# A change to a kernel

A Trainium2 kernel in Tile. Each change is traced through the code before it is run; then its result is given, and at the end why.

## The inputs

From the reference program:

~~~python
D_MODEL = 2048
BATCH = 1
SEQ = 256
DEPTH = 2
GRID_W = 64
CTX_LEN = 256
GLA_HEADS = 4
GLA_DK = 256
GLA_DV = 256
GLA_KEY_W = GLA_HEADS * GLA_DK
GLA_VAL_W = GLA_HEADS * GLA_DV
GLA_GATE_RANK = 16
GLA_TAU = 16.0
GLA_CHUNK = 64
CONV_W = D_MODEL // 2
CONV_K = 3
POOL_W = D_MODEL
POOL_WINDOWS = (2, 4, 8, 16)
POOL_GROUP = POOL_W // len(POOL_WINDOWS)
E_SIZES = (GLA_KEY_W, GLA_VAL_W, GLA_GATE_RANK, GLA_GATE_RANK, GLA_KEY_W, GLA_VAL_W,
           CONV_W, CONV_W, CONV_W, CONV_W)
E_IN = sum(E_SIZES)
E_STATE_COLS = GLA_KEY_W + GLA_VAL_W + 2 * GLA_GATE_RANK
E_MIX = GLA_VAL_W + CONV_W
O_IN = 2 * POOL_W
LN_EPS = 1e-5
kernel_name = 'hybrid_gla_shortconv_pool_deepnorm_prefix'
_drawn_inputs = setup_inputs
def setup_inputs(seed: int = 0) -> dict:
    key = jax.random.key(seed)
    ks = jax.random.split(key, 20)
    ne = (DEPTH + 1) // 2
    no = DEPTH // 2
    beta = (8.0 * DEPTH) ** -0.25
    def nrm(k, shape, s):
        return jax.random.normal(k, shape, jnp.float32) * s
    return {
        'x': nrm(ks[0], (BATCH, SEQ, D_MODEL), 1.0),
        'c': nrm(ks[1], (BATCH, D_MODEL), 1.0),
        'ctx': nrm(ks[2], (BATCH, CTX_LEN, D_MODEL), 1.0),
        'c_ctx': nrm(ks[3], (D_MODEL,), 1.0),
        'w_ada': nrm(ks[4], (DEPTH, D_MODEL, 3 * D_MODEL), 0.5 * D_MODEL ** -0.5),
        'b_ada': nrm(ks[5], (DEPTH, 3 * D_MODEL), 0.02),
        'ln_g': 1.0 + nrm(ks[6], (DEPTH, D_MODEL), 0.02),
        'ln_b': nrm(ks[7], (DEPTH, D_MODEL), 0.02),
        'w_in_e': nrm(ks[8], (ne, D_MODEL, E_IN), D_MODEL ** -0.5),
        'w_gate_f': nrm(ks[9], (ne, GLA_GATE_RANK, GLA_KEY_W), GLA_GATE_RANK ** -0.5),
        'b_gate_f': nrm(ks[10], (ne, GLA_KEY_W), 0.1),
        'w_gate_b': nrm(ks[11], (ne, GLA_GATE_RANK, GLA_KEY_W), GLA_GATE_RANK ** -0.5),
        'b_gate_b': nrm(ks[12], (ne, GLA_KEY_W), 0.1),
        'gla_norm_w': 1.0 + nrm(ks[13], (ne, GLA_DV), 0.02),
        'conv_w': nrm(ks[14], (ne, CONV_K, CONV_W), CONV_K ** -0.5),
        'w_out_e': nrm(ks[15], (ne, E_MIX, D_MODEL), beta * E_MIX ** -0.5),
        'w_in_o': nrm(ks[16], (no, D_MODEL, O_IN), D_MODEL ** -0.5),
        'w_pool': nrm(ks[17], (no, len(POOL_WINDOWS), POOL_GROUP, POOL_GROUP), POOL_GROUP ** -0.5),
        'pool_scale': 1.0 + nrm(ks[18], (no, POOL_W), 0.02),
        'w_out_o': nrm(ks[19], (no, POOL_W, D_MODEL), beta * POOL_W ** -0.5),
    }
def setup_inputs(seed=0):
    import zlib
    import numpy as np
    out = dict(_drawn_inputs(seed))
    spreads = {}
    factors = {'ctx': 6.51,
     'c_ctx': 8.0,
     'b_ada': 6.833,
     'w_gate_f': 8.0,
     'b_gate_f': 8.0,
     'w_gate_b': 8.0,
     'b_gate_b': 8.0,
     'gla_norm_w': 48.163,
     'pool_scale': 49.293}
    for name, (base, spread) in spreads.items():
        noise = np.random.default_rng([zlib.crc32(name.encode()), seed]).standard_normal(out[name].shape)
        drawn = base * np.exp(spread * noise) if base else spread * noise
        out[name] = jnp.asarray(drawn.astype(out[name].dtype))
    for name, factor in factors.items():
        out[name] = (out[name] * factor).astype(out[name].dtype)
    return out
~~~

## The kernel

This version passes the check below. Parts that the changes do not touch are left out, as marked.

~~~python
import math
from contextlib import ExitStack, contextmanager
import concourse.bass as bass
import concourse.tile as tile
from concourse import mybir
from concourse.masks import make_identity
from concourse._compat import with_exitstack
F32 = mybir.dt.float32
F32R = mybir.dt.float32r
I32 = mybir.dt.int32
AF = mybir.ActivationFunctionType
ALU = mybir.AluOpType
AX = mybir.AxisListType
PSUM = bass.MemoryType.PSUM
P = 128
D = 2048
KT = D // P
SEQ = 256
NSLOT = 31
TAU = 16.0
EPS = 1e-5
ALPHA = math.sqrt(2.0)
ADA_V = 3
ADA_SLOT = None
ADA_PE = ((), ())
HALVES = True
UF_ACT = 1
KRAW = False
GW_AT = 12
ADA_0 = {}
ADA_ORDER = "cgh"
ADA_O = 1
ADA_PRIO = 0
ADA_C = 0.8
ADA_X = 0.4
ADA_1 = 0.55
LA_LOAD = 2
FILLS = {2: [(0, 0, 2)], 4: [(0, 2, 2)], 6: [(0, 4, 2)], 8: [(0, 6, 2)]}
FILL_PRIO = 0
SPLIT_PRIO = 300
SPLIT_PRIO0 = 0
XC_PRIO = 0
SPLIT_0 = 2
ADA_ENG = ("v", "v", "v", "v")
WIDE_E = 2
WIDE_1 = (2, 3)
TILE_1 = 4
PRE_1 = 2
LN_PRIO = 400
WIDE_O = 2
B_V = 4500
B_X = 3000
LA_SPLIT = 1
JG = 4
STAGES = (1, 1, 2, 2, 2, 2, 2, 2, 2)
@with_exitstack
def kernel_body(
    ctx: ExitStack,
    tc: tile.TileContext,
    x: bass.AP,
    c: bass.AP,
    ctx_in: bass.AP,
    c_ctx: bass.AP,
    w_ada: bass.AP,
    b_ada: bass.AP,
    ln_g: bass.AP,
    ln_b: bass.AP,
# ... lines 68 to 80 left out
):
    nc = tc.nc
    names = {}
    def nm(s):
        names[s] = names.get(s, 0) + 1
        return f"{s}_{names[s]}"
    cpool = ctx.enter_context(tc.tile_pool(name="cpool", bufs=1))
    wraw = ctx.enter_context(tc.tile_pool(name="wraw", bufs=4))
    whp = ctx.enter_context(tc.tile_pool(name="whp", bufs=4))
    wlp = ctx.enter_context(tc.tile_pool(name="wlp", bufs=4))
    s4p = ctx.enter_context(tc.tile_pool(name="s4p", bufs=NSLOT))
    accp = ctx.enter_context(tc.tile_pool(name="accp", bufs=4, space=PSUM))
    mpp = ctx.enter_context(tc.tile_pool(name="mpp", bufs=4, space=PSUM))
    @contextmanager
    def prio(offset):
        old = tc.cur_priority
        tc.cur_priority = max(0, old + offset)
        start = tc.cur_priority
        yield
        tc.cur_priority = old + tc.cur_priority - start
    def const(shape, dt, name):
        return cpool.tile(shape, dt, tag=name, name=name)
    def slot(shape, dt=F32, name="s"):
        return s4p.tile(shape, dt, tag="s4", name=nm(name))
    def mp(shape, name="mp"):
        return mpp.tile(shape, F32, tag="mp", name=nm(name))
    def acc_bank(name="acc"):
        return accp.tile([P, 512], F32, tag="acc", name=nm(name))
    def raw_tile(shape, name="raw"):
        return wraw.tile(shape, F32, tag="raw", name=nm(name))
    smp = ctx.enter_context(tc.tile_pool(name="smp", bufs=2))
    def small(shape, name):
        return smp.tile(shape, F32, tag=name, name=nm(name))
    x0, cx0, o0 = x[0], ctx_in[0], out[0]
    ident = const([P, P], F32, "ident")
    make_identity(nc, ident)
    def load_unit(src, k0, nk, n0, nw=512):
        small_ = KRAW and nk * nw <= 1024
        r = slot([P, nk, nw], F32, "kraw") if small_ else raw_tile([P, nk, nw])
        nc.sync.dma_start(
            r, src[k0 * P : (k0 + nk) * P, n0 : n0 + nw].rearrange("(k p) n -> p k n", p=P)
        )
        return r
    def split_unit(r, nk, wide=False):
        parts = []
        for j in range(0, nk, 2):
# ... lines 127 to 129 left out
            else:
                h = whp.tile([P, w, 512], F32R, tag="wh", name=nm("wh"))
                l = wlp.tile([P, w, 512], F32R, tag="wl", name=nm("wl"))
# ... lines 133 to 137 left out
    specs = []
    wide = set()
# ... lines 140 to 142 left out
    def w_ahead(nl, ns):
        top = len(specs)
        while wst["s"] < min(top, wst["u"] + ns):
            w_load(wst["s"] + 1)
            i = wst["s"]
            with prio(-SPLIT_PRIO if n0_done[0] else -SPLIT_PRIO0):
                wparts[i] = split_unit(wraws.pop(i), specs[i][2], i in wide)
            wst["s"] = i + 1
        w_load(min(top, wst["u"] + nl))
    def w_load(n):
        while wst["l"] < n:
            i = wst["l"]
            wraws[i] = load_unit(*specs[i])
            wst["l"] = i + 1
    def w_next(spec, nl=None, ns=None):
        i = wst["u"]
        assert specs[i][1:] == spec[1:], (specs[i], spec)
        w_ahead(1 + (LA_LOAD if nl is None else nl), 1 + (LA_SPLIT if ns is None else ns))
        wst["u"] = i + 1
        return wparts.pop(i)
    def mm3(acc, u, w, start, stop):
        (uh, ul), (wh, wl) = u, w
        nc.tensor.matmul(out=acc, lhsT=uh, rhs=wh, start=start, stop=False)
        nc.tensor.matmul(out=acc, lhsT=uh, rhs=wl, start=False, stop=False)
        nc.tensor.matmul(out=acc, lhsT=ul, rhs=wh, start=False, stop=stop)
# ... lines 168 to 171 left out
    def as_rows(ap1d):
        return ap1d.rearrange("(k p) -> k p", p=P)
    nc.sync.dma_start(crow[0:16, :], as_rows(c[0]))
    nc.scalar.dma_start(crow[16:32, :], as_rows(c_ctx))
    xcs = {}
    def load_xc(k0, n, q=nc.sync):
        w, n0 = n * P, k0 * P
        with prio(-XC_PRIO):
            xc = slot([P, 4, w], F32, "xc")
            q.dma_start(xc[:, 0:2, :], x0[:, n0 : n0 + w].rearrange("(t p) n -> p t n", p=P))
            q.dma_start(xc[:, 2:4, :], cx0[:, n0 : n0 + w].rearrange("(t p) n -> p t n", p=P))
        return xc
    nc.scalar.dma_start(rows0, as_rows(b_ada[0, 0 : 2 * D]))
    xcs[0] = load_xc(0, STAGES[0], nc.scalar)
# ... lines 186 to 199 left out
    pc = mp([P, 32], "pc")
    nc.tensor.transpose(out=pc, in_=crow, identity=ident[:32, :32])
    nc.scalar.activation(sil[:, :, 2:4], pc.rearrange("p (v k) -> p k v", v=2), AF.Silu)
    colT = const([P, 154], F32, "colT")
# ... lines 204 to 209 left out
    def cols_0():
        pc0 = mp([P, 32], "pc0")
        nc.tensor.transpose(out=pc0, in_=rows0, identity=ident[:32, :32])
        nc.vector.tensor_copy(colT[:, 0:32], pc0)
    def cols_1():
        pc1 = mp([P, 122], "pc1")
        nc.tensor.transpose(out=pc1[:, 0:96], in_=rows1, identity=ident[:96, :96])
        nc.tensor.transpose(out=pc1[:, 96:122], in_=rows2, identity=ident[:26, :26])
        nc.vector.tensor_copy(colT[:, 32:154], pc1)
        nc.vector.tensor_scalar(out=nbg, in0=colT[:, 96:112], scalar1=-1.0, scalar2=None, op0=ALU.mult)
    wr_acc = slot([P, 1024], F32, "wr_acc")
    wr = wr_acc[:, 0:512].rearrange("p (k n) -> p k n", n=32)
    r_acc = wr_acc[:, 512:1024]
    nc.gpsimd.dma_start(wr, w_in_e[0][:, D : D + 32].rearrange("(k p) n -> p k n", p=P))
    def mod_rows(k0, n):
        nw = n * P
        ps = mp([P, nw], "ada")
        nk = 2048 // nw
        for half, c0 in ((0, D + k0 * P), (1, k0 * P)):
            for kk in range(0, KT, nk):
                r = load_unit(w_ada[0], kk, nk, c0, nw)
                for j in range(nk):
                    kt = kk + j
                    g = kt % 4
                    nc.tensor.matmul(
                        out=ps[32 * g : 32 * g + 32, :], lhsT=sil[:, kt, 2 - 2 * half : 34 - 2 * half], rhs=r[:, j, :],
                        start=half == 0 and kt < 4, stop=half == 1 and kt >= KT - 4,
                    )
        return ps
    arow_ins = []
    def to_cols(ps, nw):
        n = nw // P
        a = small([P, 512], "arow")
        arow_ins.append(nc.scalar.copy(a[:, :nw], ps))
        pt = mp([P, n, 4], "adaT")
        for q in range(n):
            nc.tensor.matmul(out=pt[:, q, :], lhsT=a[:, q * P : (q + 1) * P], rhs=sel4, start=True, stop=True)
        return pt
    def add_bias(dst, pt, bias, one):
        if one:
            nc.vector.scalar_tensor_tensor(out=dst, in0=pt, scalar=1.0, in1=bias, op0=ALU.add, op1=ALU.add)
        else:
            nc.vector.tensor_tensor(out=dst, in0=pt, in1=bias, op=ALU.add)
    modT = const([P, KT, 4], F32, "modT")
    scT, shT = modT[:, :, 0:2], modT[:, :, 2:4]
    uxh, uxl, uch, ucl = [], [], [], []
    for q in range(4):
        uxh.append(slot([P, 4, SEQ], F32R, "uxh"))
        uxl.append(slot([P, 4, SEQ], F32R, "uxl"))
        uch.append(slot([P, 4, SEQ], F32R, "uch"))
        ucl.append(slot([P, 4, SEQ], F32R, "ucl"))
    def utile(m, kt):
        hs, ls = (uxh, uxl) if m < 2 else (uch, ucl)
        s = slice((m % 2) * P, (m % 2) * P + P)
        return hs[kt // 4][:, kt % 4, s], ls[kt // 4][:, kt % 4, s]
    knat = [slot([P, 1024], F32, "knat") for _ in range(4)]
    W_E, W_P, W_OE, W_OO, W_O = w_in_e[0], w_pool[0], w_out_e[0], w_out_o[0], w_in_o[0]
    k0 = 0
    for n in STAGES:
        for nb in range(2):
            specs.append((W_E, k0, n, nb * 512))
        k0 += n
        for nb, kt, nk in FILLS.get(k0, ()):
            specs.append((W_E, kt, nk, 1024 + nb * 512))
            wide.add(len(specs) - 1)
    def block(src, n0, quads=range(4)):
        for q in quads:
            specs.append((src, 4 * q, 4, n0))
    OE_ORDER = [(nb, (0, 1, 2, 3)) for nb in range(4)]
    OO_ORDER = [(nb, (0, 1, 2, 3)) for nb in range(4)]
    def widen(n):
        wide.update(range(len(specs) - n, len(specs)))
    filled = [[kt + j for f in FILLS.values() for nb, kt, nk in f if nb == n for j in range(nk)] for n in range(2)]
    V_Q = [[q for q in range(4) if 4 * q not in filled[n]] for n in range(2)]
    for nb in range(2):
        block(W_E, 1024 + nb * 512, V_Q[nb])
    for nb in range(2):
        block(W_E, 2080 + nb * 512)
    for nb in range(2):
        block(W_E, 3104 + nb * 512)
    for i in range(2):
        for n0 in (5152, 6176, 7200, 4128):
            block(W_E, n0 + i * 512)
    for nb, qs in OE_ORDER:
        block(W_OE, nb * 512, qs)
    widen(WIDE_E)
    for g in range(4):
        if g == 0:
            wide.update(len(specs) + i for i in WIDE_1)
        block(W_O, g * 512)
        block(W_O, D + g * 512)
        block(W_P[g], 0, (0,))
    for nb, qs in OO_ORDER:
        block(W_OO, nb * 512, qs)
    widen(WIDE_O)
    quad_u = []
    def stage_u(k0, n):
        w, n0 = n * P, k0 * P
        xc = xcs.pop(k0, None)
        if xc is None:
            xc = load_xc(k0, n)
        xs, cs = xc[:, 0:2, :], xc[:, 2:4, :]
        ps = mod_rows(k0, n)
        if k0 == 0:
            cols_0()
        if k0 == 4:
            cols_1()
        if k0 == GW_AT:
            gate_weights()
        pt = to_cols(ps, w)
        ks = slice(k0, k0 + n)
        add_bias(scT[:, ks, :], pt[:, :, 0:2], bT[0][:, 16 + k0 : 16 + k0 + n].unsqueeze(2).to_broadcast([P, n, 2]), True)
        add_bias(shT[:, ks, :], pt[:, :, 2:4], bT[0][:, ks].unsqueeze(2).to_broadcast([P, n, 2]), False)
        for j in range(n):
            kt = k0 + j
            if kt % 2 == 0:
                quad_u.append(slot([P, 2, 512], F32, "u"))
            u = quad_u[-1]
            px = mp([P, 512], "px")
            for t in range(2):
                nc.tensor.transpose(out=px[:, t * P : (t + 1) * P], in_=xs[:, t, j * P : (j + 1) * P], identity=ident)
                nc.tensor.transpose(out=px[:, 256 + t * P : 256 + (t + 1) * P], in_=cs[:, t, j * P : (j + 1) * P], identity=ident)
            ux, uc = u[:, kt % 2, 0:256], u[:, kt % 2, 256:512]
            nc.scalar.activation(ux, px[:, 0:256], AF.Identity, bias=shT[:, kt, 0:1], scale=scT[:, kt, 0:1])
            nc.vector.tensor_scalar(
                out=uc, in0=px[:, 256:512], scalar1=scT[:, kt, 1:2], scalar2=shT[:, kt, 1:2], op0=ALU.mult, op1=ALU.add
            )
            q, i = kt // 4, kt % 4
            nc.scalar.copy(uxh[q][:, i, :], ux)
            nc.scalar.copy(uch[q][:, i, :], uc)
            nc.vector.tensor_tensor(out=uxl[q][:, i, :], in0=ux, in1=uxh[q][:, i, :].bitcast(F32), op=ALU.subtract)
            nc.vector.tensor_tensor(out=ucl[q][:, i, :], in0=uc, in1=uch[q][:, i, :].bitcast(F32), op=ALU.subtract)
            if i == 3:
                pr = mp([P, 512], "pr")
                for g in range(4):
                    kk = kt - 3 + g
                    nc.tensor.matmul(
                        out=pr[32 * g : 32 * g + 32, :], lhsT=wr[:, kk, :], rhs=quad_u[kk // 2][:, kk % 2, :],
                        start=True, stop=True,
                    )
                if q == 0:
                    nc.vector.tensor_copy(r_acc, pr)
                else:
                    nc.vector.tensor_tensor(out=r_acc, in0=pr, in1=r_acc, op=ALU.add)
    def stage_k(k0, n):
        for nb in range(2):
            parts = w_next((W_E, k0, n, nb * 512), 0, 0)
            for m in range(4):
                acc = acc_bank("kacc")
                for j in range(n):
                    mm3(acc, utile(m, k0 + j), parts[j], j == 0, j == n - 1)
                dst = knat[m][:, nb * 512 : (nb + 1) * 512]
                if k0 == 0:
                    nc.scalar.copy(dst, acc)
                else:
                    nc.vector.tensor_tensor(out=dst, in0=acc, in1=dst, op=ALU.add)
    wps = []
    def gate_weights():
        for d, wg in enumerate((w_gate_f, w_gate_b)):
            w0 = slot([96, 1024], F32, "wg")
            nc.vector.memset(w0, 0.0)
            for b in range(3):
                nc.scalar.dma_start(w0[32 * b + 16 * d : 32 * b + 16 * d + 16, :], wg[0])
            wp = slot([96, 1024], F32R, "wp")
            nc.scalar.copy(wp, w0)
            nc.vector.tensor_tensor(out=wp[32:64, :], in0=w0[32:64, :], in1=wp[32:64, :].bitcast(F32), op=ALU.subtract)
            wps.append(wp)
    vnat = []
    def v_fill(nb, kt, nk):
        parts = w_next((W_E, kt, nk, 1024 + nb * 512), 0, 0)
        if not vnat:
            vnat.extend(slot([P, 1024], F32, "vnat") for _ in range(4))
        with prio(FILL_PRIO):
            for m in range(4):
                acc = acc_bank("vfill")
                for j in range(nk):
                    mm3(acc, utile(m, kt + j), parts[j], j == 0, j == nk - 1)
                dst = vnat[m][:, nb * 512 : (nb + 1) * 512]
                if kt == filled[nb][0]:
                    nc.scalar.copy(dst, acc)
                else:
                    nc.vector.tensor_tensor(out=dst, in0=acc, in1=dst, op=ALU.add)
    ones = const([P, P], F32, "ones")
    nc.vector.memset(ones, 1.0)
    scT1 = const([P, KT], F32, "scT1")
    shT1 = const([P, KT], F32, "shT1")
    ada_credit = [0.0, 0.0]
    def ENG(names):
        return names and [{"v": nc.vector, "g": nc.gpsimd}[n] for n in names]
    ada_bg = []
    def pump_ada(n):
        while n > 0 and ada_bg:
            try:
                next(ada_bg[0])
                n -= 1
            except StopIteration:
                ada_bg.pop(0)
    def ada_unit(layer, k0, n0):
        if not ADA_SLOT:
            r = load_unit(w_ada[layer], k0, 4, n0)
            return [r[:, j, :] for j in range(4)]
        q = {"s": nc.sync, "g": nc.gpsimd}[ADA_SLOT]
        parts = []
        for k in (k0, k0 + 2):
            r = slot([P, 2, 512], F32, "araw")
            q.dma_start(r, w_ada[layer][k * P : (k + 2) * P, n0 : n0 + 512].rearrange("(k p) n -> p k n", p=P))
            parts += [r[:, 0, :], r[:, 1, :]]
        return parts
    def ada_acc_gen(layer, n0, hold):
        ps = mp([P, 512], "adl")
        for k0 in range(0, KT, 4):
            r = ada_unit(layer, k0, n0)
            for j in range(4):
                nc.tensor.matmul(
                    out=ps[32 * j : 32 * j + 32, :], lhsT=sil[:, k0 + j, 2:34], rhs=r[j],
                    start=k0 == 0, stop=k0 == KT - 4)
            if k0 < KT - 4:
                yield
        hold.append(ps)
        yield
    gt_done = {}
    def ada_rows_gen(layer, dst, engs):
        for nb in range(4):
            if nb % 2 == 0:
                dst.append(slot([P, 2, 512], F32, "gt"))
            g = dst[nb // 2][:, nb % 2, :]
            n0 = 2 * D + nb * 512
            nc.gpsimd.dma_start(g, b_ada[layer : layer + 1, n0 : n0 + 512].to_broadcast([P, 512]))
            a = small([P, 512], "aacc1")
            for k0 in range(0, KT, 4):
                ada_accum(ada_unit(layer, k0, n0), k0, a, engs)
                if k0 == KT - 4:
                    yield
                    pb = mp([P, 512], "gtb")
                    nc.tensor.matmul(out=pb, lhsT=ones, rhs=a, start=True, stop=True)
                    nc.vector.tensor_tensor(out=g, in0=pb, in1=g, op=ALU.add)
                    gt_done.setdefault(id(dst), set()).add(nb)
                yield
    def ada_accum(r, k0, a, engs):
        e = engs[(k0 // 4) % len(engs)]
        with prio(ADA_PRIO):
            for j in range(4):
                sc = sil[:, k0 + j, 2:3]
                if k0 + j == 0:
                    e.tensor_scalar(out=a, in0=r[j], scalar1=sc, scalar2=None, op0=ALU.mult)
                else:
                    e.scalar_tensor_tensor(out=a, in0=r[j], scalar=sc, in1=a, op0=ALU.mult, op1=ALU.add)
    def ada_cols_gen(layer, n0, dst, bias, one, engs, on_pe=()):
        for nb in range(4):
            ns = slice(4 * nb, 4 * nb + 4)
            if nb in on_pe:
                hold = []
                for _ in ada_acc_gen(layer, n0 + nb * 512, hold):
                    if not hold:
                        yield
                add_bias(dst[:, ns], to_cols(hold[0], 512)[:, :, 0], bias[:, ns], one)
                yield
                continue
            a = small([P, 512], "aacc1")
            for k0 in range(0, KT, 4):
                ada_accum(ada_unit(layer, k0, n0 + nb * 512), k0, a, engs)
                yield
            yield
            pt = mp([P, 4], "adaS")
            for q in range(4):
                nc.tensor.matmul(out=pt[:, q : q + 1], lhsT=a[:, q * P : (q + 1) * P], rhs=ones[:, 0:1], start=True, stop=True)
            add_bias(dst[:, ns], pt, bias[:, ns], one)
    gt0, gt1 = [], []
    jobs = {
        "c": lambda: ada_cols_gen(1, D, scT1, bT[1][:, 16:32], True, ENG(ADA_ENG[0]), ADA_PE[0]),
        "h": lambda: ada_cols_gen(1, 0, shT1, bT[1][:, 0:16], False, ENG(ADA_ENG[1]), ADA_PE[1]),
        "g": lambda: ada_rows_gen(0, gt0, ENG(ADA_ENG[2])),
    }
    ada_bg.extend(jobs[n]() for n in ADA_ORDER)
    prev, k0 = None, 0
    for n in STAGES:
        if prev:
            w_ahead(2, SPLIT_0)
        stage_u(k0, n)
        if prev:
            stage_k(*prev)
            pump_ada(ADA_0.get(sum(prev), 0))
            for f in FILLS.get(sum(prev), ()):
                v_fill(*f)
        elif SPLIT_0:
            with tc.issue_after(arow_ins[0].ins):
                w_ahead(2, 2)
        prev = (k0, n)
        k0 += n
    n0_done[0] = True
    w_ahead(4, 2)
    stage_k(*prev)
    bg = []
    bg_credit = [0.0]
    def pump(budget):
        bg_credit[0] = min(bg_credit[0], 0.0) + budget
        while bg_credit[0] > 0 and bg:
            try:
                bg_credit[0] -= next(bg[0])
            except StopIteration:
                bg.pop(0)
    def drain(gen=None):
        while bg and (gen is None or gen in bg):
            pump(1e9 if gen is None else 1)
    later = []
    def flush():
        now, later[:] = later[:], []
        for f in now:
            f()
    def tick(budget):
        flush()
        pump(budget)
        ada_credit[0] += ada_credit[1]
        pump_ada(int(ada_credit[0]))
        ada_credit[0] -= int(ada_credit[0])
    def gemm(src, n0, quads, ms, getu, accs, first=True, last=True, budget=0.0):
        for qi, q in enumerate(quads):
            parts = w_next((src, 4 * q, 4, n0))
            for j0 in range(0, 4, JG):
                for m in ms:
                    for j in range(j0, j0 + JG):
                        mm3(accs[m], getu(m, 4 * q + j), parts[j],
                            first and qi == 0 and j == 0, last and qi == len(quads) - 1 and j == 3)
            tick(budget)
    def gemm_by_tile(groups, getu, done, budget=0.0, between=None, halves=False):
        units = [(src, n0, q) for src, n0, quads, accs, last in groups for q in quads]
        parts = {}
        for i, (src, n0, q) in enumerate(units):
            parts[n0, q] = w_next((src, 4 * q, 4, n0), LA_LOAD, max(0, min(len(units) - 1 - i, LA_SPLIT)))
        for m in range(2):
            for gi, (src, n0, quads, accs, last) in enumerate(groups):
                cols = [slice(0, 256), slice(256, 512)] if halves and m else [slice(0, 512)]
                if halves and m:
                    accs.append(acc_bank("oacc"))
                for ci, cs in enumerate(cols):
                    for q in quads:
                        for j in range(4):
                            wh, wl = parts[n0, q][j]
                            mm3(accs[m + ci][:, cs], getu(m, 4 * q + j), (wh[:, cs], wl[:, cs]), q == quads[0] and j == 0, last and q == quads[-1] and j == 3)
                    if last:
                        done(m, cs, ci == len(cols) - 1)
            if m == 0 and between:
                between()
        for _ in units:
            tick(budget)
    LEVELS = (1, 2, 4, 8, 16, 32)
    ji = slot([P, 96], I32, "ji")
# ... lines 557 to 560 left out
    nc.vector.tensor_tensor(out=jx, in0=ji, in1=jp, op=ALU.bitwise_xor)
    nc.vector.tensor_scalar(out=jx, in0=jx, scalar1=31, scalar2=None, op0=ALU.bitwise_and)
    jxf = slot([P, 96], F32, "jxf")
    nc.vector.tensor_copy(jxf, jx)
    masks = {}
    for m in LEVELS[:-1]:
        ge = slot([P, 32], F32, "ge")
        nc.vector.tensor_scalar(out=ge, in0=jxf[:, 0:32], scalar1=float(m), scalar2=None, op0=ALU.is_ge)
        masks[m] = const([P, 32], I32, f"mask{m}")
        nc.vector.scalar_tensor_tensor(out=masks[m], in0=jxf[:, 0:32], scalar=float(2 * m), in1=ge, op0=ALU.is_lt, op1=ALU.mult)
    sel = slot([P, 96], F32, "sel")
    nc.vector.tensor_scalar(out=sel, in0=jxf, scalar1=0.0, scalar2=None, op0=ALU.is_equal)
    two_i = const([P, 32], F32, "two_i")
    nc.vector.tensor_scalar(out=two_i, in0=sel[:, 0:32], scalar1=2.0, scalar2=None, op0=ALU.mult)
    rst64 = const([P, 256], F32, "rst64")
    nc.vector.memset(rst64, 1.0)
    nc.vector.memset(rst64[:, ::64], 0.0)
    kTx = [slot([P, 4, SEQ], F32, "kTx") for _ in range(2)]
    kTc = [slot([P, 4, SEQ], F32, "kTc") for _ in range(2)]
    def to_channels(nat, dst, use_act):
        n = len(dst) * 4
        for ct in range(0, n, 2):
            pt = mp([P, 2, SEQ], "nT")
            for i in range(2):
                for t in range(2):
                    nc.tensor.transpose(
                        out=pt[:, i, t * P : (t + 1) * P], in_=nat[t][:, (ct + i) * P : (ct + i + 1) * P], identity=ident
                    )
            d = dst[ct // 4][:, ct % 4 : ct % 4 + 2, :]
            if use_act:
                nc.scalar.copy(d, pt)
            else:
                nc.vector.tensor_copy(d, pt)
            yield 700
    def kt_gen():
        yield from to_channels(knat[0:2], kTx, True)
        yield from to_channels(knat[2:4], kTc, True)
    gates = {}
    def gate_gen():
        pr = mp([96, 512], "rsel")
        nc.tensor.matmul(out=pr, lhsT=sel, rhs=r_acc, start=True, stop=True)
        rp = slot([96, 512], F32R, "rp")
        ins = nc.scalar.copy(rp, pr)
        nc.vector.tensor_tensor(out=rp[64:96, :], in0=pr[64:96, :], in1=rp[64:96, :].bitcast(F32), op=ALU.subtract)
        with tc.issue_after(ins.ins):
            load = nc.scalar.preload_act_table_set("natural_log_exp_and_others")
        yield 2000
        for hp in range(2):
            res = {}
            for d in range(2):
                pt = []
                g = slot([P, 4, SEQ], F32, "G")
                e = slot([P, 4, SEQ], F32, "E")
                for half in range(2):
                    a = slot([P, 2, 512], F32, "ga")
                    for i in range(2):
                        ci = half * 2 + i
                        ct = hp * 4 + ci
                        pz = mp([P, 512], "pz")
                        nc.tensor.matmul(out=pz, lhsT=wps[d][:, ct * P : (ct + 1) * P], rhs=rp, start=True, stop=True)
                        bias, nbias = bgT[d][:, ct : ct + 1], nbg[:, 8 * d + ct : 8 * d + ct + 1]
                        with tc.issue_after(load.ins):
                            nc.scalar.activation(a[:, i, :], pz, AF.Abs, bias=bias, scale=1.0)
                            for dst, sl in ((g, slice(0, 256)), (e, slice(256, 512))):
                                nc.scalar.activation(dst[:, ci, :], pz[:, sl], AF.Relu, bias=nbias, scale=-1.0)
                    nc.scalar.activation(a, a, AF.Exp, scale=-1.0)
                    nc.scalar.activation(a, a, AF.Ln, bias=1.0, scale=1.0)
                    h2 = slice(2 * half, 2 * half + 2)
                    nc.vector.tensor_tensor(out=a[:, :, 0:256], in0=a[:, :, 0:256], in1=g[:, h2, :], op=ALU.add)
                    nc.vector.tensor_tensor(out=a[:, :, 256:512], in0=a[:, :, 256:512], in1=e[:, h2, :], op=ALU.add)
                    pt.append(a)
                    yield 2500
                for half in range(2):
                    xin = pt[half][:, :, 0:256]
                    cin = pt[half][:, :, 256:512]
                    go = g[:, 2 * half : 2 * half + 2, :]
                    eo = e[:, 2 * half : 2 * half + 2, :]
                    for i in range(2):
                        gi, xi, ei, ci = go[:, i, :], xin[:, i, :], eo[:, i, :], cin[:, i, :]
                        one = ones[:, 0:1].to_broadcast([P, 255])
                        if d == 0:
                            nc.vector.tensor_tensor_scan(
                                out=gi, data0=rst64, data1=xi, initial=0.0, op0=ALU.mult, op1=ALU.add)
                            nc.vector.tensor_tensor_scan(
                                out=ei[:, 254::-1], data0=one, data1=ci[:, 255:0:-1], initial=0.0, op0=ALU.mult, op1=ALU.add)
                        else:
                            nc.vector.tensor_tensor_scan(
                                out=gi[:, ::-1], data0=rst64, data1=xi[:, ::-1], initial=0.0, op0=ALU.mult, op1=ALU.add)
                            nc.vector.tensor_tensor_scan(
                                out=ei[:, 1:256], data0=one, data1=ci[:, 0:255], initial=0.0, op0=ALU.mult, op1=ALU.add)
                    ends = eo[:, :, 255:256] if d == 0 else eo[:, :, 0:1]
                    nc.gpsimd.memset(ends, 0.0)
                    yield 1800
                nc.scalar.activation(e, e, AF.Exp, scale=-1.0 / TAU)
                nc.vector.tensor_tensor(out=e, in0=e, in1=kTc[hp], op=ALU.mult)
                res["fb"[d]] = (g, e)
                yield 1200
            gates[hp] = res
    ada_credit[1] = ADA_V
    for _ in kt_gen():
        pass
    if not vnat:
        vnat.extend(slot([P, 1024], F32, "vnat") for _ in range(4))
    gg = gate_gen()
    bg.append(gg)
    for nb in range(2):
        accs = [acc_bank("vacc") for _ in range(4)]
        gemm(W_E, 1024 + nb * 512, V_Q[nb], range(4), utile, accs, budget=B_V)
        for m in range(4):
            dst = vnat[m][:, nb * 512 : (nb + 1) * 512]
            if len(V_Q[nb]) < 4:
                nc.vector.tensor_tensor(out=dst, in0=accs[m], in1=dst, op=ALU.add)
            else:
                nc.scalar.copy(dst, accs[m])
    qT = [slot([P, 4, SEQ], F32, "qT") for _ in range(2)]
    def x_block(n0, evac, budget):
        accs = [acc_bank("xacc") for _ in range(2)]
        gemm(W_E, n0, range(4), range(2), utile, accs, budget=budget)
        for m in range(2):
            evac(m, accs[m])
    ada_credit[1] = ADA_X
    for nb in range(2):
        qn = slot([P, 2, 512], F32, "qn")
        x_block(2080 + nb * 512, lambda m, a: nc.scalar.activation(qn[:, m, :], a, AF.Copy, scale=1.0 / 16.0), B_X)
        later.append(lambda nb=nb, qn=qn: [0 for _ in to_channels([qn[:, 0, :], qn[:, 1, :]], [qT[nb]], True)])
    ybh = [None, None]
    ybl = [None, None]
    gs = {}
    S32 = const([P, 4, 32], F32, "S32")
    def gla_gen(hp):
        gf, kcf = gates[hp]["f"]
        gb, kcb = gates[hp]["b"]
        qt, kt_ = qT[hp], kTx[hp]
        def halves(t, m):
            return t.rearrange("p c (n two m) -> p (c n) two m", two=2, m=m)
        def exps(t):
            nc.scalar.activation(t, t, AF.Exp, scale=-1.0 / TAU)
        def mul(o, a, b):
            nc.vector.tensor_tensor(out=o, in0=a, in1=b, op=ALU.mult)
        def sub(o, a, b):
            nc.vector.tensor_tensor(out=o, in0=a, in1=b, op=ALU.subtract)
        S = slot([P, 4, P], F32, "S")
        def scores(xk, xq, flip=0):
            ps = mp([P, 4, 32], "ps")
            for h in range(2):
                for t in range(2):
                    for ct in range(2):
                        for b in range(4):
                            k0, q0 = t * P + 32 * b, t * P + 32 * (b ^ flip)
                            nc.tensor.matmul(
                                out=ps[32 * b : 32 * b + 32, 2 * h + t, :], lhsT=xk[:, 2 * h + ct, k0 : k0 + 32],
                                rhs=xq[:, 2 * h + ct, q0 : q0 + 32], start=ct == 0, stop=ct == 1)
            return ps
        ps = scores(kt_, qt)
        nc.vector.tensor_tensor(out=S32, in0=ps, in1=two_i.unsqueeze(1).to_broadcast([P, 4, 32]), op=ALU.mult)
        yield 700
        def fill_in(m, xk, xq):
            ps = scores(xk, xq, m // 32)
            if m < 32:
                nc.vector.copy_predicated(out=S32, mask=masks[m].unsqueeze(1).to_broadcast([P, 4, 32]), data=ps)
            else:
                for b in range(4):
                    r = slice(32 * b, 32 * b + 32)
                    f = 32 * (b ^ 1)
                    nc.scalar.copy(S[r, :, f : f + 32], ps[r])
                    nc.scalar.copy(S[r, :, r], S32[r])
        todo = None
        for m in LEVELS:
            g4, b4 = halves(gf, m), halves(gb, m)
# ... lines 730 to 759 left out
        def ch(t):
            return t.rearrange("p c (n t) -> p (c n) t", t=64)
# ... lines 762 to 782 left out
        def scale(t, s, n, w=1):
            sl = t[:, :, 64 * n : 64 * (n + w)]
            mul(sl, sl, s.to_broadcast([P, 4, 64 * w]))
# ... lines 786 to 797 left out
        X = slot([P, 4, P], F32, "X")
# ... lines 799 to 806 left out
        C = slot([P, 4, SEQ], F32, "C")
# ... lines 808 to 851 left out
    def ln_exp_tables():
        with tc.issue_after(last_silu[0].ins):
            return nc.scalar.preload_act_table_set("natural_log_exp_and_others")
    def rsqrt_act(v):
        a, t, y = (small([P, 1], f"ra{n}") for n in "aty")
        nc.scalar.activation(t, v, AF.Ln, bias=eps, scale=1.0)
        nc.scalar.activation(y, t, AF.Exp, scale=-0.5)
        nc.vector.tensor_scalar(out=a, in0=v, scalar1=EPS, scalar2=-0.5, op0=ALU.add, op1=ALU.mult)
        nc.vector.scalar_tensor_tensor(out=t, in0=y, scalar=a, in1=y, op0=ALU.mult, op1=ALU.mult)
        nc.vector.scalar_tensor_tensor(out=y, in0=t, scalar=1.5, in1=y, op0=ALU.add, op1=ALU.mult)
        return y
# ... lines 863 to 869 left out
        for _ in range(3):
# ... lines 871 to 878 left out
    def gb_evac(nb):
        gs[nb] = slot([P, 2, 512], F32, "gs")
        def f(m, a):
            nc.scalar.activation(gs[nb][:, m, :], a, AF.Silu)
        return f
    bg.append(gla_gen(0))
    bg.append(gla_gen(1))
    B = B_X
    for nb in range(2):
# ... lines 888 to 917 left out
        n0 = i * 512
# ... lines 919 to 922 left out
        def silu_evac(m, a):
            last_silu[0] = nc.scalar.activation(g[:, m, :], a, AF.Silu)
        x_block(7200 + n0, silu_evac, B)
        x_block(4128 + n0, lambda m, a: nc.vector.tensor_tensor(out=g[:, m, :], in0=a, in1=g[:, m, :], op=ALU.mult), B)
        later.append(lambda i=i, u=u, g=g: conv(i, u, g))
    drain()
    def ln_blocks(src, order, getu, res, gt, budget, after, before=None, between=None, halves=False):
        rt, accs, seen = {}, {}, {}
        def add(nb, m, cs=slice(0, 512)):
            if nb not in rt:
                rt[nb] = res(nb)
            while ada_bg and not (len(gt) > nb // 2 and nb in gt_done.get(id(gt), ())):
                pump_ada(1)
            t = small([P, 512], "arow")[:, cs]
            nc.vector.tensor_tensor(out=t, in0=accs[nb][m + (cs.start > 0)][:, cs], in1=gt[nb // 2][:, nb % 2, cs], op=ALU.mult)
            r = rt[nb][:, m, cs]
            nc.vector.scalar_tensor_tensor(out=r, in0=r, scalar=ALPHA, in1=t, op0=ALU.mult, op1=ALU.add)
            parts = [r] if not (halves and m) or cs != slice(0, 512) else [r[:, 0:256], r[:, 256:512]]
            for v in parts:
                nc.vector.bn_stats(out=cst[m][:, seen_st[m], :], in_=v)
                seen_st[m] += 1
        def done(m, cs, end):
            with prio(-LN_PRIO if m else 0):
                add(order[-1][0], m, cs)
                if not end:
                    return
                mv = small([P, 2], "mv")
                nc.vector.bn_aggr(out=mv, in_=cst[m][:, 0 : seen_st[m], :])
                after(m, rt, mv[:, 0:1], mv[:, 1:2])
        seen_st = [0, 0]
        for nb, qs in order[:-1]:
# ... lines 954 to 963 left out
        nb, qs = order[-1]
        accs[nb] = [acc_bank("oacc") for _ in range(2)]
# ... lines 966 to 968 left out
    def getu_e(m, kt):
        h, l = (ybh, ybl) if kt < 8 else (yah, yal)
        i = (kt % 8) // 4
        s = slice(m * P, (m + 1) * P)
        return h[i][:, kt % 4, s], l[i][:, kt % 4, s]
    def res0(nb):
        r = slot([P, 2, 512], F32, "xr")
        nc.gpsimd.dma_start(r, x0[:, nb * 512 : (nb + 1) * 512].rearrange("(t p) n -> p t n", p=P))
        return r
# ... lines 978 to 981 left out
    def cols_ab():
        ln_exp_tables()
        pump_ada(1000)
        nc.vector.tensor_tensor(out=A1, in0=lngT, in1=scT1, op=ALU.mult)
        nc.vector.tensor_tensor(out=B1, in0=lnbT, in1=scT1, op=ALU.mult)
        nc.vector.tensor_tensor(out=B1, in0=B1, in1=shT1, op=ALU.add)
# ... lines 988 to 990 left out
        for nb in range(4):
# ... lines 992 to 1009 left out
    def bcast_row(row, nb):
        t = slot([P, 512], F32, "row")
        nc.gpsimd.dma_start(t, row[nb * 512 : (nb + 1) * 512].unsqueeze(0).to_broadcast([P, 512]))
        return t
    def x1_gen():
        for nb in range(4):
            for row, op in ((ln_g[0], ALU.mult), (ln_b[0], ALU.add)):
                t = bcast_row(row, nb)
                nc.vector.tensor_tensor(out=rt[nb], in0=rt[nb], in1=t.unsqueeze(1).to_broadcast([P, 2, 512]), op=op)
                yield 1200
    ada_bg.append(ada_rows_gen(1, gt1, ENG(ADA_ENG[3])))
    ada_credit[1] = ADA_1
    B = 2500
    def getu_1(m, kt):
        s = slice(m * P, (m + 1) * P)
        return u1h[kt // 4][:, kt % 4, s], u1l[kt // 4][:, kt % 4, s]
    def o_block(n0, evac, quads=(0, 1, 2, 3), accs=None):
        first = accs is None
        if first:
            accs = [acc_bank("xacc") for _ in range(2)]
        gemm(W_O, n0, quads, range(2), getu_1, accs, first=first, budget=B)
        for m in range(2):
            evac(m, accs[m])
# ... lines 1033 to 1035 left out
    def pool_in(g, xp):
        X = slot([P, 4, SEQ], F32, "X1")
# ... lines 1038 to 1044 left out
        def R(t, r, n=1):
            return t[:, :, 64 * r : 64 * (r + n)]
# ... lines 1047 to 1102 left out
        later.append(lambda g=g, xp=xp: pool_in(g, xp))
        gate = slot([P, 2, 512], F32, "gate")
        def gate_evac(m, a):
            last_silu[0] = nc.scalar.activation(gate[:, m, :], a, AF.Silu)
        o_block(D + g * 512, gate_evac, rest, gaccs)
        accs = [acc_bank("pacc") for _ in range(2)]
        def getz(m, kt):
            s = slice(m * P, (m + 1) * P)
            return zs[g][0][:, kt, s], zs[g][1][:, kt, s]
        gemm(w_pool[0, g], 0, (0,), range(2), getz, accs, budget=B)
        for m in range(2):
            tt(out=gate[:, m, :], in0=accs[m], in1=gate[:, m, :], op=ALU.mult)
        later.append(lambda g=g, gate=gate: to_y1(g, gate))
    def getu_o(m, kt):
        s = slice(m * P, (m + 1) * P)
        return y1h[kt // 4][:, kt % 4, s], y1l[kt // 4][:, kt % 4, s]
# ... lines 1119 to 1122 left out
    for nb in range(4):
# ... lines 1124 to 1127 left out
    def finish(m, rt, mean, var):
        rstd = rsqrt_act(var)
        for nb in range(4):
            r = rt[nb][:, m, :]
            nc.vector.scalar_tensor_tensor(out=r, in0=r, scalar=mean, in1=lgb[nb][:, 0, :], op0=ALU.subtract, op1=ALU.mult)
            nc.vector.scalar_tensor_tensor(out=r, in0=r, scalar=rstd, in1=lgb[nb][:, 1, :], op0=ALU.mult, op1=ALU.add)
            nc.sync.dma_start(o0[m * P : (m + 1) * P, nb * 512 : (nb + 1) * 512], r)
    ln_blocks(W_OO, OO_ORDER, getu_o, lambda nb: rt[nb], gt1, B, finish, ln_exp_tables, halves=HALVES)
_INS = ['x', 'c', 'ctx', 'c_ctx', 'w_ada', 'b_ada', 'ln_g', 'ln_b', 'w_in_e', 'w_gate_f', 'b_gate_f', 'w_gate_b',
        'b_gate_b', 'gla_norm_w', 'conv_w', 'w_out_e', 'w_in_o', 'w_pool', 'pool_scale', 'w_out_o']
_OUTS = [((1, 256, 2048), 'float32')]
def kernel(**inputs):
# ... lines 1140 to 1146 left out
    for name in _INS:
        a = _np.ascontiguousarray(inputs[name])
        arrays[f"in_{name}_dram"] = a
        args.append(nc.dram_tensor(f"in_{name}_dram", a.shape, _mybir.dt.from_np(a.dtype), kind="ExternalInput").ap())
    for i, (shape, dtype) in enumerate(_OUTS):
        dt = _mybir.dt.from_np(_np.dtype(dtype))
        args.append(nc.dram_tensor(f"out_{i}_dram", shape, dt, kind="ExternalOutput").ap())
# ... lines 1154 to 1159 left out
~~~

## The check

Each version is built for the chip and then run in the instruction-level simulator with its race detector on. The run must end, and the outputs must be finite and agree with the reference within bounds. A version can fail by a data race, a semaphore race, a deadlock, NaN or inf, wrong values, a read of memory that it has not written, or a refusal by the build. The simulator fills memory that was never written with NaN and refuses most reads of bytes that still belong to an earlier tile. Tile gives a tile its slot at its first write; tiles of one tag take their slots in the order in which the code first writes them, while other ready work may be reordered; a deadlock over slots is found when the kernel is built. The race detector takes semaphore waits and drains, with what follows from them, as order. Queue order serves between TensorE's matmuls and transposes, except in the row-tile case below; on another engine it does not order a compute instruction's write after an earlier compute instruction's read, whatever the distance. It also counts as data races, when nothing orders them, two engines on one PSUM bank and 32-partition quadrant, reads included; two matmuls from different row tiles of one tiling mode into one bank and quadrant; and two Pool instructions in which different Q7 cores both read or both write the same 16 partitions, the cores being counted from each operand's start partition. A wait on an engine's compute instruction covers its earlier compute instructions. Most reads of SBUF or PSUM bytes last written under another tensor's name are refused, padding included.

## Change 1, to the kernel above

~~~diff
--- before.py
+++ after.py
@@ -27,7 +27,6 @@
 UF_ACT = 1
 KRAW = False
 GW_AT = 12
-ADA_0 = {}
 ADA_ORDER = "cgh"
 ADA_O = 1
 ADA_PRIO = 0
@@ -35,8 +34,7 @@
 ADA_X = 0.4
 ADA_1 = 0.55
 LA_LOAD = 2
-FILLS = {2: [(0, 0, 2)], 4: [(0, 2, 2)], 6: [(0, 4, 2)], 8: [(0, 6, 2)]}
-FILL_PRIO = 0
+PR_PRIO = 200
 SPLIT_PRIO = 300
 SPLIT_PRIO0 = 0
 XC_PRIO = 0
@@ -52,7 +50,7 @@
 B_X = 3000
 LA_SPLIT = 1
 JG = 4
-STAGES = (1, 1, 2, 2, 2, 2, 2, 2, 2)
+STAGES = (1, 1, 2, 4, 4, 4)
 @with_exitstack
 def kernel_body(
     ctx: ExitStack,
@@ -252,26 +250,19 @@
             nc.vector.tensor_tensor(out=dst, in0=pt, in1=bias, op=ALU.add)
     modT = const([P, KT, 4], F32, "modT")
     scT, shT = modT[:, :, 0:2], modT[:, :, 2:4]
-    uxh, uxl, uch, ucl = [], [], [], []
-    for q in range(4):
-        uxh.append(slot([P, 4, SEQ], F32R, "uxh"))
-        uxl.append(slot([P, 4, SEQ], F32R, "uxl"))
-        uch.append(slot([P, 4, SEQ], F32R, "uch"))
-        ucl.append(slot([P, 4, SEQ], F32R, "ucl"))
+    uh = [slot([P, 2, 512], F32R, "uh") for _ in range(KT // 2)]
+    ul = [slot([P, 2, 512], F32R, "ul") for _ in range(KT // 2)]
     def utile(m, kt):
-        hs, ls = (uxh, uxl) if m < 2 else (uch, ucl)
-        s = slice((m % 2) * P, (m % 2) * P + P)
-        return hs[kt // 4][:, kt % 4, s], ls[kt // 4][:, kt % 4, s]
-    knat = [slot([P, 1024], F32, "knat") for _ in range(4)]
+        s = slice(m * P, (m + 1) * P)
+        return uh[kt // 2][:, kt % 2, s], ul[kt // 2][:, kt % 2, s]
+    kacc = [slot([P, 2, 512], F32, "kacc") for _ in range(4)]
+    kTx, kTc = [], []
     W_E, W_P, W_OE, W_OO, W_O = w_in_e[0], w_pool[0], w_out_e[0], w_out_o[0], w_in_o[0]
     k0 = 0
     for n in STAGES:
         for nb in range(2):
             specs.append((W_E, k0, n, nb * 512))
         k0 += n
-        for nb, kt, nk in FILLS.get(k0, ()):
-            specs.append((W_E, kt, nk, 1024 + nb * 512))
-            wide.add(len(specs) - 1)
     def block(src, n0, quads=range(4)):
         for q in quads:
             specs.append((src, 4 * q, 4, n0))
@@ -279,10 +270,8 @@
     OO_ORDER = [(nb, (0, 1, 2, 3)) for nb in range(4)]
     def widen(n):
         wide.update(range(len(specs) - n, len(specs)))
-    filled = [[kt + j for f in FILLS.values() for nb, kt, nk in f if nb == n for j in range(nk)] for n in range(2)]
-    V_Q = [[q for q in range(4) if 4 * q not in filled[n]] for n in range(2)]
     for nb in range(2):
-        block(W_E, 1024 + nb * 512, V_Q[nb])
+        block(W_E, 1024 + nb * 512)
     for nb in range(2):
         block(W_E, 2080 + nb * 512)
     for nb in range(2):
@@ -304,11 +293,10 @@
     widen(WIDE_O)
     quad_u = []
     def stage_u(k0, n):
-        w, n0 = n * P, k0 * P
-        xc = xcs.pop(k0, None)
-        if xc is None:
-            xc = load_xc(k0, n)
-        xs, cs = xc[:, 0:2, :], xc[:, 2:4, :]
+        w = n * P
+        halves = [(k, min(2, k0 + n - k)) for k in range(k0, k0 + n, 2)]
+        tiles = [xcs.pop(k, None) for k, _ in halves]
+        tiles = [load_xc(*h) if t is None else t for t, h in zip(tiles, halves)]
         ps = mod_rows(k0, n)
         if k0 == 0:
             cols_0()
@@ -325,44 +313,56 @@
             if kt % 2 == 0:
                 quad_u.append(slot([P, 2, 512], F32, "u"))
             u = quad_u[-1]
+            xc, c0 = tiles[j // 2], (j % 2) * P
             px = mp([P, 512], "px")
-            for t in range(2):
-                nc.tensor.transpose(out=px[:, t * P : (t + 1) * P], in_=xs[:, t, j * P : (j + 1) * P], identity=ident)
-                nc.tensor.transpose(out=px[:, 256 + t * P : 256 + (t + 1) * P], in_=cs[:, t, j * P : (j + 1) * P], identity=ident)
+            for t in range(4):
+                nc.tensor.transpose(out=px[:, t * P : (t + 1) * P], in_=xc[:, t, c0 : c0 + P], identity=ident)
             ux, uc = u[:, kt % 2, 0:256], u[:, kt % 2, 256:512]
             nc.scalar.activation(ux, px[:, 0:256], AF.Identity, bias=shT[:, kt, 0:1], scale=scT[:, kt, 0:1])
             nc.vector.tensor_scalar(
                 out=uc, in0=px[:, 256:512], scalar1=scT[:, kt, 1:2], scalar2=shT[:, kt, 1:2], op0=ALU.mult, op1=ALU.add
             )
-            q, i = kt // 4, kt % 4
-            nc.scalar.copy(uxh[q][:, i, :], ux)
-            nc.scalar.copy(uch[q][:, i, :], uc)
-            nc.vector.tensor_tensor(out=uxl[q][:, i, :], in0=ux, in1=uxh[q][:, i, :].bitcast(F32), op=ALU.subtract)
-            nc.vector.tensor_tensor(out=ucl[q][:, i, :], in0=uc, in1=uch[q][:, i, :].bitcast(F32), op=ALU.subtract)
-            if i == 3:
-                pr = mp([P, 512], "pr")
-                for g in range(4):
-                    kk = kt - 3 + g
-                    nc.tensor.matmul(
-                        out=pr[32 * g : 32 * g + 32, :], lhsT=wr[:, kk, :], rhs=quad_u[kk // 2][:, kk % 2, :],
-                        start=True, stop=True,
-                    )
-                if q == 0:
-                    nc.vector.tensor_copy(r_acc, pr)
-                else:
-                    nc.vector.tensor_tensor(out=r_acc, in0=pr, in1=r_acc, op=ALU.add)
+            h, l = uh[kt // 2][:, kt % 2, :], ul[kt // 2][:, kt % 2, :]
+            nc.scalar.copy(h, u[:, kt % 2, :])
+            nc.vector.tensor_tensor(out=l, in0=u[:, kt % 2, :], in1=h.bitcast(F32), op=ALU.subtract)
+            if kt % 4 == 3:
+                ranks(kt)
+    def ranks(kt):
+        pr = mp([P, 512], "pr")
+        def product(g):
+            kk = kt - 3 + g
+            return nc.tensor.matmul(
+                out=pr[32 * g : 32 * g + 32, :], lhsT=wr[:, kk, :], rhs=quad_u[kk // 2][:, kk % 2, :], start=True, stop=True)
+        with prio(-PR_PRIO):
+            first = product(3)
+            with tc.issue_after(first.ins):
+                for g in range(3):
+                    product(g)
+        if kt == 3:
+            nc.vector.tensor_copy(r_acc, pr)
+        else:
+            nc.vector.tensor_tensor(out=r_acc, in0=pr, in1=r_acc, op=ALU.add)
     def stage_k(k0, n):
         for nb in range(2):
             parts = w_next((W_E, k0, n, nb * 512), 0, 0)
-            for m in range(4):
+            if k0 + n == KT:
+                kTx.append(slot([P, 4, SEQ], F32, "kTx"))
+                kTc.append(slot([P, 4, SEQ], F32, "kTc"))
+            for i in range(4):
                 acc = acc_bank("kacc")
+                cs = slice(i * P, (i + 1) * P)
                 for j in range(n):
-                    mm3(acc, utile(m, k0 + j), parts[j], j == 0, j == n - 1)
-                dst = knat[m][:, nb * 512 : (nb + 1) * 512]
+                    kt = k0 + j
+                    wh, wl = parts[j]
+                    mm3(acc, (wh[:, cs], wl[:, cs]), (uh[kt // 2][:, kt % 2, :], ul[kt // 2][:, kt % 2, :]), j == 0, j == n - 1)
+                dst = kacc[2 * nb + i // 2][:, i % 2, :]
                 if k0 == 0:
                     nc.scalar.copy(dst, acc)
+                elif k0 + n < KT:
+                    nc.vector.tensor_tensor(out=dst, in0=acc, in1=dst, op=ALU.add)
                 else:
-                    nc.vector.tensor_tensor(out=dst, in0=acc, in1=dst, op=ALU.add)
+                    for t, cols in ((kTx, slice(0, 256)), (kTc, slice(256, 512))):
+                        nc.vector.tensor_tensor(out=t[nb][:, i, :], in0=acc[:, cols], in1=dst[:, cols], op=ALU.add)
     wps = []
     def gate_weights():
         for d, wg in enumerate((w_gate_f, w_gate_b)):
@@ -374,21 +374,6 @@
             nc.scalar.copy(wp, w0)
             nc.vector.tensor_tensor(out=wp[32:64, :], in0=w0[32:64, :], in1=wp[32:64, :].bitcast(F32), op=ALU.subtract)
             wps.append(wp)
-    vnat = []
-    def v_fill(nb, kt, nk):
-        parts = w_next((W_E, kt, nk, 1024 + nb * 512), 0, 0)
-        if not vnat:
-            vnat.extend(slot([P, 1024], F32, "vnat") for _ in range(4))
-        with prio(FILL_PRIO):
-            for m in range(4):
-                acc = acc_bank("vfill")
-                for j in range(nk):
-                    mm3(acc, utile(m, kt + j), parts[j], j == 0, j == nk - 1)
-                dst = vnat[m][:, nb * 512 : (nb + 1) * 512]
-                if kt == filled[nb][0]:
-                    nc.scalar.copy(dst, acc)
-                else:
-                    nc.vector.tensor_tensor(out=dst, in0=acc, in1=dst, op=ALU.add)
     ones = const([P, P], F32, "ones")
     nc.vector.memset(ones, 1.0)
     scT1 = const([P, KT], F32, "scT1")
@@ -488,9 +473,6 @@
         stage_u(k0, n)
         if prev:
             stage_k(*prev)
-            pump_ada(ADA_0.get(sum(prev), 0))
-            for f in FILLS.get(sum(prev), ()):
-                v_fill(*f)
         elif SPLIT_0:
             with tc.issue_after(arow_ins[0].ins):
                 w_ahead(2, 2)
@@ -575,8 +557,6 @@
     rst64 = const([P, 256], F32, "rst64")
     nc.vector.memset(rst64, 1.0)
     nc.vector.memset(rst64[:, ::64], 0.0)
-    kTx = [slot([P, 4, SEQ], F32, "kTx") for _ in range(2)]
-    kTc = [slot([P, 4, SEQ], F32, "kTc") for _ in range(2)]
     def to_channels(nat, dst, use_act):
         n = len(dst) * 4
         for ct in range(0, n, 2):
@@ -592,9 +572,6 @@
             else:
                 nc.vector.tensor_copy(d, pt)
             yield 700
-    def kt_gen():
-        yield from to_channels(knat[0:2], kTx, True)
-        yield from to_channels(knat[2:4], kTc, True)
     gates = {}
     def gate_gen():
         pr = mp([96, 512], "rsel")
@@ -657,21 +634,14 @@
                 yield 1200
             gates[hp] = res
     ada_credit[1] = ADA_V
-    for _ in kt_gen():
-        pass
-    if not vnat:
-        vnat.extend(slot([P, 1024], F32, "vnat") for _ in range(4))
+    vnat = [slot([P, 1024], F32, "vnat") for _ in range(4)]
     gg = gate_gen()
     bg.append(gg)
     for nb in range(2):
         accs = [acc_bank("vacc") for _ in range(4)]
-        gemm(W_E, 1024 + nb * 512, V_Q[nb], range(4), utile, accs, budget=B_V)
+        gemm(W_E, 1024 + nb * 512, range(4), range(4), utile, accs, budget=B_V)
         for m in range(4):
-            dst = vnat[m][:, nb * 512 : (nb + 1) * 512]
-            if len(V_Q[nb]) < 4:
-                nc.vector.tensor_tensor(out=dst, in0=accs[m], in1=dst, op=ALU.add)
-            else:
-                nc.scalar.copy(dst, accs[m])
+            nc.scalar.copy(vnat[m][:, nb * 512 : (nb + 1) * 512], accs[m])
     qT = [slot([P, 4, SEQ], F32, "qT") for _ in range(2)]
     def x_block(n0, evac, budget):
         accs = [acc_bank("xacc") for _ in range(2)]
~~~

### Trace

1. Diff in order.
- Constants: `ADA_0`, `FILLS`, `FILL_PRIO` go, `PR_PRIO = 200` comes, and `STAGES` becomes (1,1,2,4,4,4).
- Sixteen tiles `uxh/uxl/uch/ucl`, x and context apart, become 8 `uh` and 8 `ul` of [P,2,512], x and context together. `knat` becomes `kacc`, and `kTx`, `kTc` start as empty lists.
- `specs` loses the fill units, and the V blocks cover all quads.
- `stage_u` loads x in halves and makes one copy and one subtract per kt. `ranks` is split out.
- `stage_k` swaps operands, giving channel-major results; its last stage writes `kTx`/`kTc`.
- `v_fill` and `kt_gen` go. `vnat` is first written after each V gemm.

2. Stage arithmetic. Starts are 0,1,2,4,8,12, so `cols_0` (0), `cols_1` (4) and `gate_weights` (12) are all still called. For n=4, `mod_rows` has nw=512 and nk=4: `ps` is 512 fp32, one 2 KiB bank, and the raw tile is 8 KiB, as for n=1 (16×128). Each g starts once (half 0, kt<4) and stops once. `to_cols` gives `pt` [P,4,4], matching the bias slices of four. This closes.

3. x tiles. For k0=4, `halves` is (4,2),(6,2); j=3 reads `tiles[1]` at c0=128, so kt=7, correct. For k0=1 it is (1,1), c0=0. Any preload in lines 186 to 199 is left out; nothing rests on it.

4. Are hi and lo written before use? `nc.scalar.copy(h, u[:, kt % 2, :])` follows the ScalarE write of columns 0:256 and the VectorE write of 256:512, and Tile tracks both. `utile(m, kt)` takes columns m*128, x for m<2 and context for m=2,3. Values agree.

5. `ranks`. At kt=3, product(3) reads `quad_u[1][:,1,:]`, then g=0..2 follow in kk=0..2. Each output is a distinct 32-partition quadrant, with K=128 throughout: column tiles, no row tiles. Each `start=True` clears only its own bank × quadrant, as the Trainium skill's PSUM page states. `r_acc` is copied at kt=3 and added at 7, 11 and 15. Moving the priority does not change dependencies. Sound.

6. `stage_k`. lhsT is a 128-column slice of the weight part and rhs is [128,512] of `uh`, so the three products are wh·uh, wh·ul, wl·uh. For (nb,i) the result is channel tile 4nb+i over 512 tokens; `kacc[2*nb + i//2][:, i%2, :]` covers 4×2 places once. The last stage (k0=12) sends 0:256 to `kTx[nb][:, i, :]` and 256:512 to `kTc`, which is the layout `to_channels` gave. VectorE reads one PSUM input. Correct values.

7. Weight order. In the loop `w_ahead(2, 2)` splits the two units of the previous stage: at n=4 these need two hi and two lo tiles each if parts are pairs, filling the 4 slots, and the earlier stage's matmuls are already traced. The printed specs for V are full quads and `gemm` asks for range(4), so the assertion holds.

8. Question: does tag "s4" still fit in `NSLOT = 31`? During stage 12: 16 u tiles, 4 `kacc`, `wr_acc`, 2 `wp`, one `wg`, 2 `u`, 2 `xc` = 28. In the last `stage_k`: 16+4+1+2+4 (`kTx`,`kTc`) = 27, plus `u` tiles draining. No trouble there.

9. After that, lifetimes differ. Before, `uch` and `ucl` (8 slots) were read by matmuls only in K and V, with m=2,3; quad by quad they were released during the second V gemm, since `x_block` calls `gemm(W_E, n0, range(4), range(2), utile, accs, ...)`. Now `uh[kt//2]` holds x as well, so all 16 tiles stay live until the last x block, `x_block(4128 + n0, ...)` at i=1.

10. V phase by hand, with B_V=4500 per tick and `gate_gen` yields of 2000, then per (hp,d) 2500, 2500, 1800, 1800, 1200.
- Tick 1: rsel and first half (`ga`, `G`, `E`).
- Tick 2: second half and both scans.
- Tick 3: E times `kTc[0]`; (0,1) first half.
- Tick 4: (0,1) second half and first scan.
- Then the first V block's evacuation, `nc.scalar.copy(vnat[m]...)`, takes 4 slots.

Live by trace then: 16 u, 4 kT, 2 `wp`, 1 `rp`, 4 G/E, one `ga` pending = 28, and `vnat` brings 32. One over, but the pending `ga` belongs to scans that need no new slot.

11. Correction toward leniency: can other ready work free enough? The (0,1) second scan releases `ga` (31 with `vnat`), and `nc.vector.tensor_tensor(out=e, in0=e, in1=kTc[hp], ...)` at d=1 releases `kTc[0]`: 30. `sel` and `wr_acc` end with the rsel matmul and are not counted. So `vnat` fits.

12. Tick 5 then starts hp=1, d=0: Abs writes `ga` (31), then Relu needs a slot for `G`, the 32nd, and `E`, the 33rd. What could release one?
- `ga` needs its Ln result added to `G` and `E`.
- `kTc[1]` waits for hp=1's E; both `wp` and `rp` are read by the remaining pz matmuls.
- hp=0's G and E, `kTx` and `vnat` wait for `gla_gen`, appended later and needing `qT`, itself an s4 tile first written after `G`.
- u tiles wait for every x block.

13. Could the x blocks run early and release u? Their matmuls need no s4 slot, but their evacuation does: `qn = slot(...)` is first written after the blocked `G` in the tag's order. `accp` has 4 banks and each x block takes 2, so at most the two q blocks' matmuls finish and the third finds no bank. The u tiles are still to be read by it. The cycle is closed: `G` waits for u, u waits for x blocks, x blocks wait for `qn`, `qn` waits behind `G`.

14. Cross-check with the passing version, whose V gemm has 2 quads for nb=0 (2 ticks) then 4. At its third tick, after quad 0 of nb=1, u is 14 (one context pair freed), kT 4, `vnat` 4, `wp`/`rp` 3, G/E 4, `ga` 1 = 30. It fits 31 because the context tiles go away. The count's method agrees with a build that passes.

15. Weighing. Values, banks, operands and weight order close; the riskiest arithmetic, the channel-major K, is right. The slot shortage does not depend on schedule, since even the most favourable reordering in steps 11 to 13 leaves `G` without a slot. Expected: the builder finds a deadlock over s4 slots in the V phase.

Verdict before the run: it deadlocks (chance of passing: 4 in 100).

### Result

The version deadlocked.

~~~text
DeadlockException: Deadlock detected!
Tile E_3_1784 (needed by I-1790, InstActivation from kernel.py::602) is waiting for a slot of tag 's4' of pool 's4p' (bufs=31); all of that tag's slots are held by E_1_1381, E_2_1579, G_1_1380, G_2_1578, G_3_1783, ga_5_1785, kTc_2_1203, kTx_1_1140, kTx_2_1202, rp_1_1376, uh_1_116, uh_2_117, uh_3_118, uh_4_119, uh_5_120, uh_6_121, uh_7_122, uh_8_123, ul_1_124, ul_2_125, ul_3_126, ul_4_127, ul_5_128, ul_6_129, ul_7_130, ul_8_131, vnat_1_1300, vnat_2_1301, vnat_3_1302, vnat_4_1303, wp_2_948.
Tile adaS_3_1890 (needed by I-1891, InstMatmult from kernel.py::460) is waiting for a slot of tag 'mp' of pool 'mpp' (bufs=4); all of that tag's slots are held by pz_10_1791, pz_11_1871, pz_12_1876, pz_9_1786.
Tile aacc1_5_2011 (needed by I-2014, InstTensorScalarPtr from kernel.py::439) is waiting for a slot of tag 'aacc1' of pool 'smp' (bufs=2); all of that tag's slots are held by aacc1_3_1697, aacc1_4_1896.
Tile raw_75_2126 (needed by I-2127, InstDMACopy from kernel.py::118) is waiting for a slot of tag 'raw' of pool 'wraw' (bufs=4); all of that tag's slots are held by raw_70_2012, raw_72_2091, raw_73_2097, raw_74_2103.
If the tiles on a line above must be live at the same time, raise bufs= for their tag or give some of them another tag.
  line 1124, in kernel: with _tile.TileContext(nc) as tc:
~~~

## Trying a fix

Steps 9 to 13 found it: `E_3_1784` finds 31 holders, among them all sixteen `uh_1`-`uh_8` and `ul_1`-`ul_8`, beside `G_3_1783`, `ga_5_1785` and four `vnat`. Context halves must sit in tiles of their own; V's eight ticks must keep six ticks' total budget.

~~~diff
--- before.py
+++ after.py
@@ -21,5 +21,5 @@
 EPS = 1e-5
 ALPHA = math.sqrt(2.0)
-ADA_V = 3
+ADA_V = 2.25
 ADA_SLOT = None
 ADA_PE = ((), ())
@@ -251,9 +251,12 @@
     modT = const([P, KT, 4], F32, "modT")
     scT, shT = modT[:, :, 0:2], modT[:, :, 2:4]
-    uh = [slot([P, 2, 512], F32R, "uh") for _ in range(KT // 2)]
-    ul = [slot([P, 2, 512], F32R, "ul") for _ in range(KT // 2)]
+    uxh = [slot([P, 4, SEQ], F32R, "uxh") for _ in range(4)]
+    uxl = [slot([P, 4, SEQ], F32R, "uxl") for _ in range(4)]
+    uch = [slot([P, 4, SEQ], F32R, "uch") for _ in range(4)]
+    ucl = [slot([P, 4, SEQ], F32R, "ucl") for _ in range(4)]
     def utile(m, kt):
-        s = slice(m * P, (m + 1) * P)
-        return uh[kt // 2][:, kt % 2, s], ul[kt // 2][:, kt % 2, s]
+        hs, ls = (uxh, uxl) if m < 2 else (uch, ucl)
+        s = slice((m % 2) * P, (m % 2) * P + P)
+        return hs[kt // 4][:, kt % 4, s], ls[kt // 4][:, kt % 4, s]
     kacc = [slot([P, 2, 512], F32, "kacc") for _ in range(4)]
     kTx, kTc = [], []
@@ -323,7 +326,8 @@
                 out=uc, in0=px[:, 256:512], scalar1=scT[:, kt, 1:2], scalar2=shT[:, kt, 1:2], op0=ALU.mult, op1=ALU.add
             )
-            h, l = uh[kt // 2][:, kt % 2, :], ul[kt // 2][:, kt % 2, :]
-            nc.scalar.copy(h, u[:, kt % 2, :])
-            nc.vector.tensor_tensor(out=l, in0=u[:, kt % 2, :], in1=h.bitcast(F32), op=ALU.subtract)
+            for hs, ls, us in ((uxh, uxl, ux), (uch, ucl, uc)):
+                h, l = hs[kt // 4][:, kt % 4, :], ls[kt // 4][:, kt % 4, :]
+                nc.scalar.copy(h, us)
+                nc.vector.tensor_tensor(out=l, in0=us, in1=h.bitcast(F32), op=ALU.subtract)
             if kt % 4 == 3:
                 ranks(kt)
@@ -352,8 +356,9 @@
                 acc = acc_bank("kacc")
                 cs = slice(i * P, (i + 1) * P)
-                for j in range(n):
-                    kt = k0 + j
-                    wh, wl = parts[j]
-                    mm3(acc, (wh[:, cs], wl[:, cs]), (uh[kt // 2][:, kt % 2, :], ul[kt // 2][:, kt % 2, :]), j == 0, j == n - 1)
+                for hs, ls, ts in ((uxh, uxl, slice(0, 256)), (uch, ucl, slice(256, 512))):
+                    for j in range(n):
+                        kt = k0 + j
+                        wh, wl = parts[j]
+                        mm3(acc[:, ts], (wh[:, cs], wl[:, cs]), (hs[kt // 4][:, kt % 4, :], ls[kt // 4][:, kt % 4, :]), j == 0, j == n - 1)
                 dst = kacc[2 * nb + i // 2][:, i % 2, :]
                 if k0 == 0:
@@ -640,5 +645,5 @@
     for nb in range(2):
         accs = [acc_bank("vacc") for _ in range(4)]
-        gemm(W_E, 1024 + nb * 512, range(4), range(4), utile, accs, budget=B_V)
+        gemm(W_E, 1024 + nb * 512, range(4), range(4), utile, accs, budget=B_V / (1 + nb))
         for m in range(4):
             nc.scalar.copy(vnat[m][:, nb * 512 : (nb + 1) * 512], accs[m])
~~~

Each quad of the second V block now releases two context tiles, so `E_3` gets a slot. Four ticks of 4500 and four of 2250 total 27000, and eight of 2.25 total 18, both as in the passing version, so later allocations should follow its trace. In K each x group stops before the context group clears bits in its bank; no row tiles arise. The remaining risk is a tight slot count around `vnat` and a slip in left-out lines. Chance of passing: 84 in 100.

The patched version passed the check.

The pass shows that context tiles of their own, together with the two budget edits, cure the slot deadlock, and channel-major K held in the simulator; the patched version was not run on a chip. "V's eight ticks must keep six ticks' total budget" is not proven: neither the `B_V` split nor `ADA_V = 2.25` was tested alone. Given up are the single copy and subtract per kt and the 512-column K products, now two of 256.

## Why change 1 failed

By the check's text, tiles of one tag get slots in first-write order, so once every slot is held, the next tile gets one only if the last accesses of some holder, reads or writes, can finish without that tile or a later first write of that tag. Before the change, `uch` and `ucl` were read by matmuls only in K and V, so the second V gemm released two per quad, with no x block needed. After it, each `uh` and `ul` tile also holds x, so all sixteen wait for the x blocks, whose evacuation needs `qn`, first written after `E`; `E_3` finds all 31 slots held and none that can be freed.

On a chip. The build stops while the instructions are being ordered, so no program exists and nothing reaches a chip.

The trace in hindsight. The forecast was right. Steps 9 to 13 decided it, apart from the count in step 12, which is false in "`G`, the 32nd, and `E`, the 33rd" and in "both `wp` and `rp` are read by the remaining pz matmuls". The four products of hp=1, d=0 ran ahead and freed the first `wp`, so `G` was the 31st and `E` the 32nd. Steps 13 and 15 inherit this in "the blocked `G`" and "leaves `G` without a slot": `G` holds one and `E` is stuck. Step 7's pairs rest on `split_unit`, partly left out. The result settles the slot doubt and bears out step 11's release of `kTc[0]`. The failing version's K values were never run; the patched version's channel-major K, with x and context products apart, passed.

To carry over. When a change merges tiles with different last readers in a tag of fixed slots, recount the live tiles at the next peak. Include releases by products that can run ahead, and check whether the readers that would free the merged tiles wait on a later first write of the same tag.
